# A change to a kernel

A Trainium2 kernel in Tile for eight cores. Each change is traced through the code before it is run; then its result is given, and at the end why.

## The inputs

From the reference program:

~~~python
D_MODEL = 1024
BATCH = 1
SEQ = 256
DEPTH = 1
N_HEADS = 8
HEAD_DIM = 128
ATTN_WIDTH = N_HEADS * HEAD_DIM
CONV_WIDTH = 1024
CONV_K = 3
MOBA_BLOCK = 256
MOBA_TOPK = 3
Q_CHUNK = 8
N_BUCKETS = 32
MAX_DISTANCE = 128
EPS = 1e-6
IN_WIDTHS = (ATTN_WIDTH, ATTN_WIDTH, ATTN_WIDTH, ATTN_WIDTH,
             CONV_WIDTH, CONV_WIDTH, CONV_WIDTH, CONV_WIDTH,
             D_MODEL, D_MODEL)
IN_COLS = sum(IN_WIDTHS)
IN_OFFSETS = tuple(int(o) for o in np.cumsum(IN_WIDTHS)[:-1])
kernel_name = "moba_shortconv_gated_hybrid_layer"
_drawn_inputs = setup_float32
def setup_float32(seed: int = 0) -> dict:
    key = jax.random.key(0)
    ks = jax.random.split(key, 13)
    nrm = jax.random.normal
    f32 = jnp.float32
    return {
        "x": nrm(ks[0], (BATCH, SEQ, D_MODEL), f32),
        "c": nrm(ks[1], (BATCH, D_MODEL), f32),
        "norm_g": 1.0 + 0.05 * nrm(ks[2], (DEPTH, D_MODEL), f32),
        "w_ada": 0.5 * D_MODEL ** -0.5 * nrm(ks[3], (DEPTH, D_MODEL, 3 * D_MODEL), f32),
        "b_ada": 0.1 * nrm(ks[4], (DEPTH, 3 * D_MODEL), f32),
        "w_in": D_MODEL ** -0.5 * nrm(ks[5], (DEPTH, D_MODEL, IN_COLS), f32),
        "conv_w": CONV_K ** -0.5 * nrm(ks[6], (DEPTH, CONV_K, CONV_WIDTH), f32),
        "w_o_attn": ATTN_WIDTH ** -0.5 * nrm(ks[7], (DEPTH, ATTN_WIDTH, D_MODEL), f32),
        "w_o_conv": CONV_WIDTH ** -0.5 * nrm(ks[8], (DEPTH, CONV_WIDTH, D_MODEL), f32),
        "w_out": D_MODEL ** -0.5 * nrm(ks[9], (DEPTH, D_MODEL, D_MODEL), f32),
        "rel_bias": 0.5 * nrm(ks[10], (N_BUCKETS, N_HEADS), f32),
        "final_g": 1.0 + 0.05 * nrm(ks[11], (D_MODEL,), f32),
    }
def setup_float32(seed=0):
    import zlib
    import numpy as np
    out = dict(_drawn_inputs(seed))
    spreads = {}
    factors = {'norm_g': 3.329, 'rel_bias': 4.818}
    for name, (base, spread) in spreads.items():
        noise = np.random.default_rng([zlib.crc32(name.encode()), seed]).standard_normal(out[name].shape)
        drawn = base * np.exp(spread * noise) if base else spread * noise
        out[name] = __import__('jax').numpy.asarray(drawn.astype(out[name].dtype))
    for name, factor in factors.items():
        out[name] = (out[name] * factor).astype(out[name].dtype)
    return out
def setup_inputs():
    return {k: jnp.asarray(v).astype(jnp.bfloat16) for k, v in setup_float32(0).items()}
~~~

## The kernel

This version passes the check below.

~~~python
import math
import ml_dtypes
import numpy as np
from concourse import bass, mybir
BF = mybir.dt.bfloat16
F32 = mybir.dt.float32
ALU = mybir.AluOpType
ACT = mybir.ActivationFunctionType
AX = mybir.AxisListType
MESH = ("core_a", "core_b", "hbm")
PAIR = ("core_a", "core_b")
MASK = -1.0e30
def input_shard_spec():
    return {
        "c": (None, MESH),
        "w_ada": (None, MESH, None),
        "conv_w": (None, None, PAIR),
        "w_o_attn": (None, PAIR, None),
        "w_o_conv": (None, PAIR, None),
        "w_out": (None, None, MESH),
        "rel_bias": (None, PAIR),
        "final_g": (MESH,),
    }
def _buckets(n):
    n = np.asarray(n)
    nf = np.maximum(n, 1).astype(np.float32)
    large = 16 + (np.log(nf / np.float32(16)) / np.float32(math.log(8.0)) * np.float32(16)).astype(np.int32)
    return np.where(n < 16, n, np.minimum(large, 31))
def _bucket_table():
    t = np.zeros((33, 384), np.float32)
    for j in range(384):
        if j <= 255:
            t[int(_buckets(255 - j)), j] = 1.0
        else:
            t[32, j] = MASK
    return t.astype(ml_dtypes.bfloat16)
def _role_table():
    t = np.zeros((2, 128, 4), np.float32)
    t[0, :, 0:3] = (1.0, 0.0, 128 ** -0.5)
    t[1, :, 0:3] = (0.0, 1.0, 1.0)
    t[1, 1:32, 3] = MASK
    t[1, 32, 3] = 1.0
    return t.reshape(256, 4)
def _after(tc, later, earlier, why):
    tc.add_manual_dep(
        later.ins,
        earlier.ins.name,
        mybir.DependencyInfo(mybir.DependencyClass.Sync, mybir.DependencyReason.DATA),
        reason=why,
    )
def kernel(tc, ins, outs):
    nc = tc.nc
    out = outs[0]
    V, S, G, T, SY = nc.vector, nc.scalar, nc.gpsimd, nc.tensor, nc.sync
    x, c, norm_g, w_ada, b_ada, w_in = (ins[k] for k in ("x", "c", "norm_g", "w_ada", "b_ada", "w_in"))
    conv_w, w_oa, w_oc, w_out = (ins[k] for k in ("conv_w", "w_o_attn", "w_o_conv", "w_out"))
    rel_bias, final_g = ins["rel_bias"], ins["final_g"]
    id_d = nc.inline_tensor(np.eye(128).astype(ml_dtypes.bfloat16), name="id_tab")
    oh_d = nc.inline_tensor(_bucket_table(), name="oh_tab")
    rev_d = nc.inline_tensor(np.ascontiguousarray(np.eye(128)[::-1]).astype(ml_dtypes.bfloat16), name="rev_tab")
    role_d = nc.inline_tensor(_role_table(), name="role_tab")
    groups = [list(range(8))]
    with (
        tc.sbuf_pool(name="sb", bufs=1) as sb,
        tc.psum_pool(name="ps", bufs=1) as ps,
    ):
        def bank(shape, dt, name):
            return ps.tile(shape, dt, name=name, tag="bank", bufs=8)
        def tile(shape, dt, name):
            return sb.tile(shape, dt, name=name)
        modp = tile([128, 16], F32, "modp")
        mod_all = tile([128, 8, 16], F32, "mod_all")
        gatep = tile([128, 8], F32, "gatep")
        gate_all = tile([128, 8, 8], F32, "gate_all")
        g_own = [tile([128, 256], BF, f"g_own{h}") for h in range(2)]
        yp = tile([128, 2, 8, 128], BF, "yp")
        y_all = [tile([128, 8, 128], BF, f"y_all{t}") for t in range(2)]
        m_own = [tile([128, 128], BF, f"m_own{t}") for t in range(2)]
        m_all = [tile([128, 8, 128], BF, f"m_all{t}") for t in range(2)]
        z_own = [tile([128, 65], F32, f"z_own{t}") for t in range(2)]
        z_all = [tile([128, 8, 65], F32, f"z_all{t}") for t in range(2)]
        shared = [t[:] for t in (mod_all, gate_all, *y_all, *m_all, *z_all)]
        with (
            tc.collective(replica_groups=groups, shared_outs=shared, sems=8) as cc,
            tc.manual_schedule(),
        ):
            def send(i, dst, src):
                cc.remote_dma_broadcast_einops(dst[:], src[:], remote_sem=cc.sems[i], repeat="R p f -> S p R f")
            def recv(i, dst):
                cc.wait_inc(cc.sems[i], 16, acquire=[dst[:]])
            S.preload_act_table_set("exp_and_others")
            wada = tile([128, 3072], BF, "wada")
            xt = tile([128, 2, 1024], BF, "xt")
            x_v = x[0].rearrange("(t p) d -> p t d", p=128)
            SY.dma_start(out=wada[:, 0:1024], in_=w_ada[0][:, 0:1024])
            SY.dma_start(out=xt[:, 0, :], in_=x_v[:, 0, :])
            SY.dma_start(out=xt[:, 1, :], in_=x_v[:, 1, :])
            SY.dma_start(out=wada[:, 1024:2048], in_=w_ada[0][:, 1024:2048])
            ccol = tile([128, 1], BF, "ccol")
            S.dma_start(out=ccol[:], in_=c[0].unsqueeze(1))
            brow = tile([1, 3072], BF, "brow")
            S.dma_start(out=brow[:], in_=b_ada[:, :])
            rows = tile([22, 128], BF, "rows")
            G.dma_start(out=rows[0:8, :], in_=norm_g[0].rearrange("(k p) -> k p", p=128))
            G.dma_start(out=rows[8:14, :], in_=conv_w[0].rearrange("j (h p) -> (j h) p", p=128))
            G.dma_start(out=rows[14:22, :], in_=b_ada[0][2048:3072].rearrange("(k p) -> k p", p=128))
            oh = tile([33, 384], BF, "oh")
            G.dma_start(out=oh[:], in_=oh_d[:, :])
            rel = tile([33, 2], BF, "rel")
            V.memset(rel[:], 1.0)
            G.dma_start(out=rel[0:32, :], in_=rel_bias[:, :])
            ident = tile([128, 128], BF, "ident")
            G.dma_start(out=ident[:], in_=id_d[:, :])
            rev = tile([128, 128], BF, "rev")
            G.dma_start(out=rev[:], in_=rev_d[:, :])
            pid = SY.partition_id()
            par = pid & 1
            blk = (pid >> 1) * 256
            w_v = w_in[0].rearrange("(k p) n -> p k n", p=128)
            slot_off = [par * 5120, par * 5120 + 1024, par * 2048 + 2048, par * 4096 + 3072]
            w4 = [None] * 4
            def load4(i):
                w4[i] = tile([128, 8, 256], BF, f"w4_{i}")
                return SY.dma_start(out=w4[i][:], in_=w_v[:, :, bass.ds(slot_off[i] + blk, 256)])
            role = tile([128, 4], F32, "role")
            SY.dma_start(out=role[:], in_=role_d[bass.ds(par * 128, 128), :])
            load4(0)
            warm = tile([128, 128], BF, "warm")
            V.memset(warm[:], 0.0)
            eps = tile([128, 1], F32, "eps")
            V.memset(eps[:], 1e-6)
            mhalf = tile([128, 1], F32, "mhalf")
            V.memset(mhalf[:], -0.5)
            quart = tile([1, 1], BF, "quart")
            V.memset(quart[:], 0.25)
            u = [tile([128, 258], BF, f"u{h}") for h in range(2)]
            for h in range(2):
                G.memset(u[h][:, 0:2], 0.0)
            pidv = V.partition_id()
            pwarm = bank([128, 512], F32, "pwarm")
            def spin(src):
                T.matmul(pwarm[:, 0 : src.shape[-1]], lhsT=warm[:], rhs=src, start=True, stop=True)
            for _ in range(3):
                spin(wada[:, 0:512])
            th = tile([128, 1], F32, "th")
            S.activation(th[:], ccol[:], ACT.Tanh, scale=0.5)
            sc = tile([128, 1], BF, "sc")
            V.scalar_tensor_tensor(out=sc[:], in0=th[:], scalar=1.0, in1=ccol[:], op0=ALU.add, op1=ALU.mult)
            pm = bank([128, 16], F32, "pm")
            def cols(dst, lo, n):
                i0 = None
                for b in range(n):
                    o = lo + b * 128
                    i = T.matmul(dst[:, b : b + 1], lhsT=wada[:, o : o + 128], rhs=sc[:], start=False, stop=True, skip_group_check=True)
                    i0 = i0 or i
                return i0
            def bias(dst, lo, n):
                for b in range(n):
                    o = lo + b * 128
                    T.matmul(
                        dst[:, b : b + 1], lhsT=brow[:, o : o + 128], rhs=quart[:],
                        start=(b == 0), stop=False, skip_group_check=True,
                    )
            bias(pm, 0, 16)
            cols(pm[:, 0:8], 0, 8)
            i_gate = cols(pm[:, 8:16], 1024, 8)
            spin(wada[:, 1536:1792])
            for i in (1, 3, 2):
                _after(tc, load4(i), i_gate, "keep the modulation exchange ahead of the weight stream")
            SY.dma_start(out=wada[:, 2048:3072], in_=w_ada[0][:, 2048:3072])
            wo = tile([128, 2, 1024], BF, "wo")
            with tc.If(par == 0) as cmp:
                SY.dma_start(out=wo[:], in_=w_oa[0].rearrange("(h p) n -> p h n", p=128))
            with cmp.Else():
                SY.dma_start(out=wo[:], in_=w_oc[0].rearrange("(h p) n -> p h n", p=128))
            wm = [tile([128, 8, 128], BF, f"wm{i}") for i in range(2)]
            for i in range(2):
                SY.dma_start(out=wm[i][:], in_=w_v[:, :, bass.ds(pid * 128 + 8192 + i * 1024, 128)])
            wout = tile([128, 8, 128], BF, "wout")
            SY.dma_start(out=wout[:], in_=w_out[0].rearrange("(k p) n -> p k n", p=128))
            fg = tile([128, 128], BF, "fg")
            SY.dma_start(out=fg[:], in_=final_g[:].unsqueeze(0).to_broadcast([128, 128]))
            junk = tile([128, 512], BF, "junk")
            junk2 = tile([128, 512], BF, "junk2")
            ms = [[tile([128, 1], F32, f"ms{t}{i}") for i in range(2)] for t in range(2)]
            mt = [tile([128, 1], F32, f"mt{t}") for t in range(2)]
            rs = [tile([128, 1], F32, f"rs{t}") for t in range(2)]
            xh = [tile([128, 1024], BF, f"xh{t}") for t in range(2)]
            for t in range(2):
                S.activation(junk[:], xt[:, t, 0:512], ACT.Square, scale=1.0 / 32.0, accum_out=ms[t][0][:])
                V.tensor_tensor_reduce(
                    out=junk2[:], in0=xt[:, t, 512:1024], in1=xt[:, t, 512:1024], scale=1.0 / 1024.0, scalar=1e-6,
                    op0=ALU.mult, op1=ALU.add, accum_out=ms[t][1][:],
                )
                V.tensor_tensor(out=mt[t][:], in0=ms[t][0][:], in1=ms[t][1][:], op=ALU.add)
                G.tensor_tensor(out=rs[t][:], in0=mt[t][:], in1=mhalf[:], op=ALU.pow)
            V.tensor_scalar(out=xh[0][:], in0=xt[:, 0, :], scalar1=rs[0][:], scalar2=None, op0=ALU.mult)
            V.tensor_scalar(out=modp[:], in0=pm[:], scalar1=0.5, scalar2=None, op0=ALU.mult)
            send(0, mod_all, modp)
            recv(0, mod_all)
            px = [bank([128, 4, 256], BF, f"px{i}") for i in range(3)]
            where = {0: (0, 0), 2: (0, 1), 4: (0, 2), 6: (0, 3), 1: (1, 0), 3: (1, 1), 5: (1, 2), 7: (2, 0)}
            prr = bank([128, 22], BF, "prr")
            def flip(t):
                for k in range(8):
                    b, i = where[k]
                    T.transpose(px[b][:, i, t * 128 : (t + 1) * 128], xh[t][:, k * 128 : (k + 1) * 128], ident[:])
            flip(0)
            erow = tile([1, 2, 384], BF, "erow")
            pe2 = [bank([1, 384], F32, f"pe{h}") for h in range(2)]
            relx = tile([33, 2], BF, "relx")
            V.tensor_scalar(
                out=relx[:], in0=rel[:], scalar1=role[0:33, 0:1], scalar2=role[0:33, 3:4], op0=ALU.mult, op1=ALU.add
            )
            for h in range(2):
                T.matmul(pe2[h][:], lhsT=relx[:, h : h + 1], rhs=oh[:], start=True, stop=True)
            for i in range(2):
                hs = slice(i * 512, (i + 1) * 512)
                V.tensor_scalar(out=xh[1][:, hs], in0=xt[:, 1, hs], scalar1=rs[1][:], scalar2=None, op0=ALU.mult)
            S.copy(erow[:, 0, :], pe2[0][:])
            S.copy(erow[:, 1, :], pe2[1][:])
            toep = tile([128, 2, 256], BF, "toep")
            for h, q in enumerate((S, G)):
                er = erow[:, h, :]
                q.dma_start(out=toep[:, h, :], in_=bass.AP(er.tensor, er.offset, [list(er.ap[0]), [1, 128], [1, 256]]))
            T.transpose(prr[:], rows[:], ident[0:22, 0:22])
            flip(1)
            spin(wada[:, 1536:1920])
            rt = tile([128, 22], F32, "rt")
            V.tensor_copy(out=rt[:], in_=prr[:])
            mods = tile([128, 16], F32, "mods")
            V.tensor_reduce(out=mods[:], in_=mod_all[:].rearrange("p r b -> p b r"), axis=AX.X, op=ALU.add)
            gs = tile([128, 8], F32, "gs")
            V.scalar_tensor_tensor(out=gs[:], in0=mods[:, 8:16], scalar=1.0, in1=rt[:, 0:8], op0=ALU.add, op1=ALU.mult)
            hT = [tile([128, 256], BF, f"hT{k}") for k in range(8)]
            for k in range(8):
                b, i = where[k]
                src = px[b][:, i, :]
                if b != 1:
                    V.tensor_scalar(
                        out=hT[k][:], in0=src, scalar1=gs[:, k : k + 1], scalar2=mods[:, k : k + 1],
                        op0=ALU.mult, op1=ALU.add,
                    )
                else:
                    S.activation(hT[k][:], src, ACT.Identity, scale=gs[:, k : k + 1], bias=mods[:, k : k + 1])
            taps = tile([128, 6], F32, "taps")
            V.tensor_scalar(out=taps[:], in0=rt[:, 8:14], scalar1=role[:, 1:2], scalar2=None, op0=ALU.mult)
            gb8 = tile([128, 8], F32, "gb8")
            V.tensor_scalar(out=gb8[:], in0=rt[:, 14:22], scalar1=0.25 * 0.125, scalar2=None, op0=ALU.mult)
            def proj(i, h, p=None, ks=range(8)):
                p = p or bank([128, 256], F32, f"pj{i}{h}")
                for k in ks:
                    T.matmul(
                        p[:], lhsT=w4[i][:, k, h * 128 : (h + 1) * 128], rhs=hT[k][:], start=(k == 0), stop=(k == 7)
                    )
                return p
            qT = [tile([128, 256], BF, f"qT{h}") for h in range(2)]
            kT = [tile([128, 256], BF, f"kT{h}") for h in range(2)]
            pq = [bank([128, 256], F32, f"pq{h}") for h in range(2)]
            for k in range(8):
                for h in range(2):
                    proj(0, h, pq[h], (k,))
            for h in range(2):
                S.activation(qT[h][:], pq[h][:], ACT.Copy, scale=role[:, 2:3])
            for h in range(2):
                p = proj(1, h)
                V.tensor_copy(out=kT[h][:], in_=p[:])
            xo = tile([128, 2, 128], BF, "xo")
            V.tensor_copy(out=xo[:], in_=xt[:, :, bass.ds(pidv * 128, 128)])
            pg = [bank([128, 256], F32, f"pg{h}") for h in range(2)]
            proj(3, 0, pg[0], range(0, 4))
            nmax = [tile([128, 1], F32, f"nmax{j}") for j in range(4)]
            ssum = [tile([128, 2], F32, f"ssum{h}") for h in range(2)]
            dp = tile([128, 4, 128], BF, "dp")
            pp = [tile([128, 384], BF, f"pp{h}") for h in range(2)]
            seg = ((0, 128), (128, 384))
            for h in range(2):
                for t in range(2):
                    a, b = seg[t]
                    w = b - a
                    j = 2 * h + t
                    pl = bank([128, 256], F32, f"pl{j}")
                    T.matmul(pl[:, 0:w], lhsT=qT[h][:, t * 128 : (t + 1) * 128], rhs=kT[h][:, 0:w], start=True, stop=False)
                    T.matmul(pl[:, 0:w], lhsT=rev[:], rhs=toep[:, h, 256 - w : 256], start=False, stop=True)
                    V.tensor_reduce(out=nmax[j][:], in_=pl[:, 0:w], axis=AX.X, op=ALU.max, negate=True)
                    S.activation(
                        pp[h][:, a:b], pl[:, 0:w], ACT.Exp, bias=nmax[j][:], accum_out=ssum[h][:, t : t + 1]
                    )
            proj(3, 0, pg[0], range(4, 8))
            tg = [tile([128, 256], BF, f"tg{h}") for h in range(2)]
            sg = [tile([128, 256], BF, f"sg{h}") for h in range(2)]
            def silu2(h):
                S.activation(tg[h][:], pg[h][:], ACT.Tanh, scale=0.5)
                V.scalar_tensor_tensor(out=sg[h][:], in0=tg[h][:], scalar=1.0, in1=pg[h][:], op0=ALU.add, op1=ALU.mult)
            y0 = [tile([128, 256], BF, f"y0{h}") for h in range(2)]
            def conv(h):
                V.tensor_tensor(out=u[h][:, 2:258], in0=qT[h][:], in1=kT[h][:], op=ALU.mult)
                V.tensor_scalar(
                    out=y0[h][:], in0=u[h][:, 2:258], scalar1=taps[:, 4 + h : 5 + h], scalar2=role[:, 0:1],
                    op0=ALU.mult, op1=ALU.add,
                )
                for j in (1, 0):
                    V.scalar_tensor_tensor(
                        out=y0[h][:], in0=u[h][:, j : j + 256], scalar=taps[:, 2 * j + h : 2 * j + h + 1], in1=y0[h][:],
                        op0=ALU.mult, op1=ALU.add,
                    )
            def norm(h):
                V.reciprocal(ssum[h][:], ssum[h][:])
                for t in range(2):
                    V.tensor_scalar(
                        out=dp[:, 2 * h + t, :], in0=ident[:], scalar1=ssum[h][:, t : t + 1], scalar2=None, op0=ALU.mult
                    )
            conv(0)
            norm(0)
            norm(1)
            silu2(0)
            V.tensor_tensor(out=sg[0][:], in0=sg[0][:], in1=y0[0][:], op=ALU.mult)
            conv(1)
            vv = [tile([128, 256], BF, f"vv{t}") for t in range(2)]
            for t in range(2):
                pv = bank([128, 256], F32, f"pv{t}")
                for k in range(8):
                    T.matmul(
                        pv[:], lhsT=hT[k][:, t * 128 : (t + 1) * 128], rhs=w4[2][:, k, :], start=(k == 0), stop=(k == 7)
                    )
                S.copy(vv[t][:], pv[:])
            pgt = bank([128, 8], F32, "pgt")
            for b in range(8):
                o = 2048 + b * 128
                T.matmul(pgt[:, b : b + 1], lhsT=wada[:, o : o + 128], rhs=sc[:], start=True, stop=True)
            V.scalar_tensor_tensor(out=gatep[:], in0=pgt[:], scalar=0.125, in1=gb8[:], op0=ALU.mult, op1=ALU.add)
            send(1, gate_all, gatep)
            recv(1, gate_all)
            proj(3, 1, pg[1], range(0, 4))
            pT = [tile([128, 384], BF, f"pT{h}") for h in range(2)]
            for h in range(2):
                pt = bank([128, 384], F32, f"pt{h}")
                for i in range(3):
                    T.matmul(
                        pt[:, i * 128 : (i + 1) * 128], lhsT=pp[h][:, i * 128 : (i + 1) * 128],
                        rhs=dp[:, 2 * h + (i > 0), :], start=True, stop=True,
                    )
                S.copy(pT[h][:], pt[:])
            proj(3, 1, pg[1], range(4, 8))
            pa = [bank([128, 256], F32, f"pa{h}") for h in range(2)]
            for h in range(2):
                hs = slice(h * 128, (h + 1) * 128)
                T.matmul(pa[h][:, 0:128], lhsT=vv[0][:, hs], rhs=pT[h][:, 0:128], start=True, stop=True)
                T.matmul(pa[h][:, 128:256], lhsT=vv[0][:, hs], rhs=pT[h][:, 128:256], start=True, stop=False)
                T.matmul(pa[h][:, 128:256], lhsT=vv[1][:, hs], rhs=pT[h][:, 256:384], start=False, stop=True)
            V.tensor_tensor(out=g_own[0][:], in0=pa[0][:], in1=sg[0][:], op=ALU.mult)
            silu2(1)
            V.tensor_tensor(out=sg[1][:], in0=sg[1][:], in1=y0[1][:], op=ALU.mult)
            V.tensor_tensor(out=g_own[1][:], in0=pa[1][:], in1=sg[1][:], op=ALU.mult)
            pmm = [bank([128, 256], F32, "pmm0")]
            def mproj(i, ks):
                for k in ks:
                    T.matmul(pmm[i][:], lhsT=wm[i][:, k, :], rhs=hT[k][:], start=(k == 0), stop=(k == 7))
            mproj(0, range(0, 4))
            yb = {}
            def ymm(b, h):
                if h == 0:
                    yb[b] = bank([128, 256], F32, f"yb{b}")
                T.matmul(yb[b][:], lhsT=wo[:, h, b * 128 : (b + 1) * 128], rhs=g_own[h][:], start=(h == 0), stop=(h == 1))
            for b in range(5):
                ymm(b, 0)
            mproj(0, range(4, 8))
            for b in range(8):
                if b >= 5:
                    ymm(b, 0)
                ymm(b, 1)
                src = yb[b][:].rearrange("p (t f) -> p t f", t=2)
                if b % 2 == 0:
                    V.tensor_copy(out=yp[:, :, b, :], in_=src)
                else:
                    S.copy(yp[:, :, b, :], src)
            for t in range(2):
                cc.remote_dma_broadcast_einops(
                    y_all[t][:], yp[:, t], remote_sem=cc.sems[2 + t], rearrange="R p S f -> S p R f"
                )
            for t in range(2):
                recv(2 + t, y_all[t])
            gcf = tile([128, 1], F32, "gcf")
            V.tensor_reduce(
                out=gcf[:], in_=gate_all[:].rearrange("p r b -> p b r")[:, bass.ds(pidv, 1), :], axis=AX.X, op=ALU.add
            )
            gcol = tile([128, 1], BF, "gcol")
            V.tensor_copy(out=gcol[:], in_=gcf[:])
            pgb = bank([128, 128], F32, "pgb")
            T.matmul(pgb[:], lhsT=gcol[:].to_broadcast([128, 128]), rhs=ident[:], start=True, stop=True)
            gb = tile([128, 128], BF, "gb")
            S.copy(gb[:], pgb[:])
            wog = tile([128, 8, 128], BF, "wog")
            V.tensor_tensor(out=wog[:], in0=wout[:], in1=gb[:].unsqueeze(1).to_broadcast([128, 8, 128]), op=ALU.mult)
            tm = tile([128, 2, 256], BF, "tm")
            pmm.append(bank([128, 256], F32, "pmm1"))
            mproj(1, range(8))
            for i in range(2):
                i_tm = S.activation(tm[:, i, :], pmm[i][:], ACT.Tanh, scale=0.5)
            _after(tc, S.preload_act_table(ACT.Sqrt), i_tm, "table for the final norm")
            for t in range(2):
                ts = slice(t * 128, (t + 1) * 128)
                py = bank([128, 2, 128], F32, f"py{t}")
                for o in range(2):
                    for j in range(4):
                        T.matmul(
                            py[:, o, :], lhsT=ident[:], rhs=y_all[t][:, 2 * j + o, :], start=(j == 0), stop=(j == 3)
                        )
                mm = tile([128, 2, 128], BF, f"mm{t}")
                V.scalar_tensor_tensor(out=mm[:], in0=tm[:, :, ts], scalar=1.0, in1=py[:], op0=ALU.add, op1=ALU.mult)
                V.tensor_tensor(out=m_own[t][:], in0=mm[:, 0, :], in1=mm[:, 1, :], op=ALU.add)
                send(4 + t, m_all[t], m_own[t])
            for t in range(2):
                recv(4 + t, m_all[t])
            for t in range(2):
                p = bank([128, 128], F32, f"pz{t}")
                T.matmul(p[:], lhsT=ident[:], rhs=xo[:, t, :], start=True, stop=False)
                for k in range(8):
                    T.matmul(p[:], lhsT=m_all[t][:, k, :], rhs=wog[:, k, :], start=False, stop=(k == 7))
                V.tensor_tensor(out=z_own[t][:].bitcast(BF)[:, 0:128], in0=p[:], in1=fg[:], op=ALU.mult)
                S.activation(junk[:, 0:128], p[:], ACT.Square, scale=1.0 / 32.0, accum_out=z_own[t][:, 64:65])
                send(6 + t, z_all[t], z_own[t])
            for t in range(2):
                recv(6 + t, z_all[t])
            out_v = out[0].rearrange("(t p) (r f) -> p t r f", p=128, f=128)
            fs = [tile([128, 1], F32, f"fs{t}") for t in range(2)]
            ob = [tile([128, 8, 128], BF, f"ob{t}") for t in range(2)]
            def scale_out(t):
                V.tensor_scalar(
                    out=ob[t][:], in0=z_all[t][:].bitcast(BF)[:, :, 0:128], scalar1=fs[t][:], scalar2=None, op0=ALU.mult
                )
                SY.dma_start(out=out_v[:, t], in_=ob[t][:])
            for t in range(2):
                V.tensor_reduce(out=fs[t][:], in_=z_all[t][:, :, 64], axis=AX.X, op=ALU.add)
                S.activation(fs[t][:], fs[t][:], ACT.Sqrt, bias=eps[:])
                if t == 0:
                    V.reciprocal(fs[0][:], fs[0][:])
            scale_out(0)
            V.reciprocal(fs[1][:], fs[1][:])
            scale_out(1)
~~~

## The check

Each version is built for the chip and then run in the instruction-level simulator with its race detector on. The run must end, and the outputs must be finite and agree with the reference within bounds. A version can fail by a data race, a semaphore race, a deadlock, NaN or inf, wrong values, a read of memory that it has not written, or a refusal by the build. The simulator fills memory that was never written with NaN and refuses most reads of bytes that still belong to an earlier tile. Tile gives a tile its slot at its first write; tiles of one tag take their slots in the order in which the code first writes them, while other ready work may be reordered; a deadlock over slots is found when the kernel is built.

## Change 1, to the kernel above

~~~diff
--- before.py
+++ after.py
@@ -55,9 +55,7 @@
     x, c, norm_g, w_ada, b_ada, w_in = (ins[k] for k in ("x", "c", "norm_g", "w_ada", "b_ada", "w_in"))
     conv_w, w_oa, w_oc, w_out = (ins[k] for k in ("conv_w", "w_o_attn", "w_o_conv", "w_out"))
     rel_bias, final_g = ins["rel_bias"], ins["final_g"]
-    id_d = nc.inline_tensor(np.eye(128).astype(ml_dtypes.bfloat16), name="id_tab")
     oh_d = nc.inline_tensor(_bucket_table(), name="oh_tab")
-    rev_d = nc.inline_tensor(np.ascontiguousarray(np.eye(128)[::-1]).astype(ml_dtypes.bfloat16), name="rev_tab")
     role_d = nc.inline_tensor(_role_table(), name="role_tab")
     groups = [list(range(8))]
     with (
@@ -100,6 +98,18 @@
             S.dma_start(out=ccol[:], in_=c[0].unsqueeze(1))
             brow = tile([1, 3072], BF, "brow")
             S.dma_start(out=brow[:], in_=b_ada[:, :])
+            ones = tile([128, 128], BF, "ones")
+            V.memset(ones[:], 1.0)
+            ident = tile([128, 128], BF, "ident")
+            G.affine_select(
+                out=ident[:], in_=ones[:], pattern=[[-1, 128]], compare_op=ALU.is_equal, fill=0.0,
+                base=0, channel_multiplier=1,
+            )
+            rev = tile([128, 128], BF, "rev")
+            G.affine_select(
+                out=rev[:], in_=ones[:], pattern=[[1, 128]], compare_op=ALU.is_equal, fill=0.0,
+                base=-127, channel_multiplier=1,
+            )
             rows = tile([22, 128], BF, "rows")
             G.dma_start(out=rows[0:8, :], in_=norm_g[0].rearrange("(k p) -> k p", p=128))
             G.dma_start(out=rows[8:14, :], in_=conv_w[0].rearrange("j (h p) -> (j h) p", p=128))
@@ -109,10 +119,6 @@
             rel = tile([33, 2], BF, "rel")
             V.memset(rel[:], 1.0)
             G.dma_start(out=rel[0:32, :], in_=rel_bias[:, :])
-            ident = tile([128, 128], BF, "ident")
-            G.dma_start(out=ident[:], in_=id_d[:, :])
-            rev = tile([128, 128], BF, "rev")
-            G.dma_start(out=rev[:], in_=rev_d[:, :])
             pid = SY.partition_id()
             par = pid & 1
             blk = (pid >> 1) * 256
@@ -164,9 +170,50 @@
             bias(pm, 0, 16)
             cols(pm[:, 0:8], 0, 8)
             i_gate = cols(pm[:, 8:16], 1024, 8)
-            spin(wada[:, 1536:1792])
+            junk = tile([128, 512], BF, "junk")
+            junk2 = tile([128, 512], BF, "junk2")
+            ms = [[tile([128, 1], F32, f"ms{t}{i}") for i in range(2)] for t in range(2)]
+            mt = [tile([128, 1], F32, f"mt{t}") for t in range(2)]
+            rs = [tile([128, 1], F32, f"rs{t}") for t in range(2)]
+            xh = [tile([128, 1024], BF, f"xh{t}") for t in range(2)]
+            for t in range(2):
+                S.activation(junk[:], xt[:, t, 0:512], ACT.Square, scale=1.0 / 32.0, accum_out=ms[t][0][:])
+                V.tensor_tensor_reduce(
+                    out=junk2[:], in0=xt[:, t, 512:1024], in1=xt[:, t, 512:1024], scale=1.0 / 1024.0, scalar=1e-6,
+                    op0=ALU.mult, op1=ALU.add, accum_out=ms[t][1][:],
+                )
+                V.tensor_tensor(out=mt[t][:], in0=ms[t][0][:], in1=ms[t][1][:], op=ALU.add)
+                G.tensor_tensor(out=rs[t][:], in0=mt[t][:], in1=mhalf[:], op=ALU.pow)
+            V.tensor_scalar(out=xh[0][:], in0=xt[:, 0, :], scalar1=rs[0][:], scalar2=None, op0=ALU.mult)
+            relx = tile([33, 2], BF, "relx")
+            V.tensor_scalar(
+                out=relx[:], in0=rel[:], scalar1=role[0:33, 0:1], scalar2=role[0:33, 3:4], op0=ALU.mult, op1=ALU.add
+            )
+            V.tensor_scalar(out=modp[:], in0=pm[:], scalar1=0.5, scalar2=None, op0=ALU.mult)
+            send(0, mod_all, modp)
+            recv(0, mod_all)
+            for i in range(2):
+                hs = slice(i * 512, (i + 1) * 512)
+                V.tensor_scalar(out=xh[1][:, hs], in0=xt[:, 1, hs], scalar1=rs[1][:], scalar2=None, op0=ALU.mult)
+            px = [bank([128, 4, 256], BF, f"px{i}") for i in range(3)]
+            where = {0: (0, 0), 2: (0, 1), 4: (0, 2), 6: (0, 3), 1: (1, 0), 3: (1, 1), 5: (1, 2), 7: (2, 0)}
+            prr = bank([128, 22], BF, "prr")
+            def flip(t, ks=range(8)):
+                for k in ks:
+                    b, i = where[k]
+                    T.transpose(px[b][:, i, t * 128 : (t + 1) * 128], xh[t][:, k * 128 : (k + 1) * 128], ident[:])
+            flip(0, (0, 1, 2, 3))
+            erow = tile([2, 384], BF, "erow")
+            pe2 = bank([2, 384], F32, "pe2")
+            T.matmul(pe2[:], lhsT=relx[:], rhs=oh[:], start=True, stop=True)
+            flip(0, (4, 5, 6, 7))
+            i_row = S.copy(erow[:], pe2[:])
+            toep = tile([128, 2, 256], BF, "toep")
+            for h in range(2):
+                er = erow[h : h + 1, :]
+                S.dma_start(out=toep[:, h, :], in_=bass.AP(er.tensor, er.offset, [list(er.ap[0]), [1, 128], [1, 256]]))
             for i in (1, 3, 2):
-                _after(tc, load4(i), i_gate, "keep the modulation exchange ahead of the weight stream")
+                _after(tc, load4(i), i_row if i == 2 else i_gate, "keep the modulation exchange ahead of the weight stream")
             SY.dma_start(out=wada[:, 2048:3072], in_=w_ada[0][:, 2048:3072])
             wo = tile([128, 2, 1024], BF, "wo")
             with tc.If(par == 0) as cmp:
@@ -180,51 +227,8 @@
             SY.dma_start(out=wout[:], in_=w_out[0].rearrange("(k p) n -> p k n", p=128))
             fg = tile([128, 128], BF, "fg")
             SY.dma_start(out=fg[:], in_=final_g[:].unsqueeze(0).to_broadcast([128, 128]))
-            junk = tile([128, 512], BF, "junk")
-            junk2 = tile([128, 512], BF, "junk2")
-            ms = [[tile([128, 1], F32, f"ms{t}{i}") for i in range(2)] for t in range(2)]
-            mt = [tile([128, 1], F32, f"mt{t}") for t in range(2)]
-            rs = [tile([128, 1], F32, f"rs{t}") for t in range(2)]
-            xh = [tile([128, 1024], BF, f"xh{t}") for t in range(2)]
-            for t in range(2):
-                S.activation(junk[:], xt[:, t, 0:512], ACT.Square, scale=1.0 / 32.0, accum_out=ms[t][0][:])
-                V.tensor_tensor_reduce(
-                    out=junk2[:], in0=xt[:, t, 512:1024], in1=xt[:, t, 512:1024], scale=1.0 / 1024.0, scalar=1e-6,
-                    op0=ALU.mult, op1=ALU.add, accum_out=ms[t][1][:],
-                )
-                V.tensor_tensor(out=mt[t][:], in0=ms[t][0][:], in1=ms[t][1][:], op=ALU.add)
-                G.tensor_tensor(out=rs[t][:], in0=mt[t][:], in1=mhalf[:], op=ALU.pow)
-            V.tensor_scalar(out=xh[0][:], in0=xt[:, 0, :], scalar1=rs[0][:], scalar2=None, op0=ALU.mult)
-            V.tensor_scalar(out=modp[:], in0=pm[:], scalar1=0.5, scalar2=None, op0=ALU.mult)
-            send(0, mod_all, modp)
-            recv(0, mod_all)
-            px = [bank([128, 4, 256], BF, f"px{i}") for i in range(3)]
-            where = {0: (0, 0), 2: (0, 1), 4: (0, 2), 6: (0, 3), 1: (1, 0), 3: (1, 1), 5: (1, 2), 7: (2, 0)}
-            prr = bank([128, 22], BF, "prr")
-            def flip(t):
-                for k in range(8):
-                    b, i = where[k]
-                    T.transpose(px[b][:, i, t * 128 : (t + 1) * 128], xh[t][:, k * 128 : (k + 1) * 128], ident[:])
-            flip(0)
-            erow = tile([1, 2, 384], BF, "erow")
-            pe2 = [bank([1, 384], F32, f"pe{h}") for h in range(2)]
-            relx = tile([33, 2], BF, "relx")
-            V.tensor_scalar(
-                out=relx[:], in0=rel[:], scalar1=role[0:33, 0:1], scalar2=role[0:33, 3:4], op0=ALU.mult, op1=ALU.add
-            )
-            for h in range(2):
-                T.matmul(pe2[h][:], lhsT=relx[:, h : h + 1], rhs=oh[:], start=True, stop=True)
-            for i in range(2):
-                hs = slice(i * 512, (i + 1) * 512)
-                V.tensor_scalar(out=xh[1][:, hs], in0=xt[:, 1, hs], scalar1=rs[1][:], scalar2=None, op0=ALU.mult)
-            S.copy(erow[:, 0, :], pe2[0][:])
-            S.copy(erow[:, 1, :], pe2[1][:])
-            toep = tile([128, 2, 256], BF, "toep")
-            for h, q in enumerate((S, G)):
-                er = erow[:, h, :]
-                q.dma_start(out=toep[:, h, :], in_=bass.AP(er.tensor, er.offset, [list(er.ap[0]), [1, 128], [1, 256]]))
+            flip(1)
             T.transpose(prr[:], rows[:], ident[0:22, 0:22])
-            flip(1)
             spin(wada[:, 1536:1920])
             rt = tile([128, 22], F32, "rt")
             V.tensor_copy(out=rt[:], in_=prr[:])
@@ -265,6 +269,13 @@
             for h in range(2):
                 p = proj(1, h)
                 V.tensor_copy(out=kT[h][:], in_=p[:])
+            y0 = [tile([128, 256], BF, f"y0{h}") for h in range(2)]
+            for h, e in ((0, V), (1, G)):
+                e.tensor_tensor(out=u[h][:, 2:258], in0=qT[h][:], in1=kT[h][:], op=ALU.mult)
+            S.activation(y0[0][:], u[0][:, 2:258], ACT.Identity, scale=taps[:, 4:5], bias=role[:, 0:1])
+            G.tensor_scalar(
+                out=y0[1][:], in0=u[1][:, 2:258], scalar1=taps[:, 5:6], scalar2=role[:, 0:1], op0=ALU.mult, op1=ALU.add
+            )
             xo = tile([128, 2, 128], BF, "xo")
             V.tensor_copy(out=xo[:], in_=xt[:, :, bass.ds(pidv * 128, 128)])
             pg = [bank([128, 256], F32, f"pg{h}") for h in range(2)]
@@ -292,30 +303,25 @@
             def silu2(h):
                 S.activation(tg[h][:], pg[h][:], ACT.Tanh, scale=0.5)
                 V.scalar_tensor_tensor(out=sg[h][:], in0=tg[h][:], scalar=1.0, in1=pg[h][:], op0=ALU.add, op1=ALU.mult)
-            y0 = [tile([128, 256], BF, f"y0{h}") for h in range(2)]
-            def conv(h):
-                V.tensor_tensor(out=u[h][:, 2:258], in0=qT[h][:], in1=kT[h][:], op=ALU.mult)
-                V.tensor_scalar(
-                    out=y0[h][:], in0=u[h][:, 2:258], scalar1=taps[:, 4 + h : 5 + h], scalar2=role[:, 0:1],
+            def tap(eng, h, j):
+                eng.scalar_tensor_tensor(
+                    out=y0[h][:], in0=u[h][:, j : j + 256], scalar=taps[:, 2 * j + h : 2 * j + h + 1], in1=y0[h][:],
                     op0=ALU.mult, op1=ALU.add,
                 )
-                for j in (1, 0):
-                    V.scalar_tensor_tensor(
-                        out=y0[h][:], in0=u[h][:, j : j + 256], scalar=taps[:, 2 * j + h : 2 * j + h + 1], in1=y0[h][:],
-                        op0=ALU.mult, op1=ALU.add,
-                    )
+            tap(V, 0, 1)
+            tap(V, 0, 0)
+            tap(G, 1, 1)
+            tap(G, 1, 0)
             def norm(h):
                 V.reciprocal(ssum[h][:], ssum[h][:])
                 for t in range(2):
                     V.tensor_scalar(
                         out=dp[:, 2 * h + t, :], in0=ident[:], scalar1=ssum[h][:, t : t + 1], scalar2=None, op0=ALU.mult
                     )
-            conv(0)
             norm(0)
             norm(1)
             silu2(0)
             V.tensor_tensor(out=sg[0][:], in0=sg[0][:], in1=y0[0][:], op=ALU.mult)
-            conv(1)
             vv = [tile([128, 256], BF, f"vv{t}") for t in range(2)]
             for t in range(2):
                 pv = bank([128, 256], F32, f"pv{t}")
@@ -400,14 +406,14 @@
             _after(tc, S.preload_act_table(ACT.Sqrt), i_tm, "table for the final norm")
             for t in range(2):
                 ts = slice(t * 128, (t + 1) * 128)
-                py = bank([128, 2, 128], F32, f"py{t}")
+                mm = tile([128, 2, 128], BF, f"mm{t}")
                 for o in range(2):
+                    py = bank([128, 128], F32, f"py{o}{t}")
                     for j in range(4):
-                        T.matmul(
-                            py[:, o, :], lhsT=ident[:], rhs=y_all[t][:, 2 * j + o, :], start=(j == 0), stop=(j == 3)
-                        )
-                mm = tile([128, 2, 128], BF, f"mm{t}")
-                V.scalar_tensor_tensor(out=mm[:], in0=tm[:, :, ts], scalar=1.0, in1=py[:], op0=ALU.add, op1=ALU.mult)
+                        T.matmul(py[:], lhsT=ident[:], rhs=y_all[t][:, 2 * j + o, :], start=(j == 0), stop=(j == 3))
+                    V.scalar_tensor_tensor(
+                        out=mm[:, o, :], in0=tm[:, o, ts], scalar=1.0, in1=py[:], op0=ALU.add, op1=ALU.mult
+                    )
                 V.tensor_tensor(out=m_own[t][:], in0=mm[:, 0, :], in1=mm[:, 1, :], op=ALU.add)
                 send(4 + t, m_all[t], m_own[t])
             for t in range(2):
~~~

### Trace

1. Hunks in order.
- H1: removes the DRAM tables `id_d` and `rev_d`.
- H2: new SBUF tile `ones` [128,128] bf16; `ident` and `rev` are built by `G.affine_select`.
- H3: removes the two GpSimd DMAs into `ident` and `rev`.
- H4: drops one `spin`; moves the norm block, `relx`, `send(0)`/`recv(0)` and the `xh[1]` scaling ahead of the weight loads; splits `flip(0)`; `pe2` becomes one bank [2,384], `erow` [2,384]; both `toep` DMAs go on S; `load4(2)` depends on `i_row`.
- H5: removes the old copy of that block; `flip(1)` now precedes the `prr` transpose.
- H6: `y0` and the `u` products move up; head 1 goes to GpSimd, the first tap of head 0 to ScalarE.
- H7: `conv` becomes `tap`; `tap(G,1,1)` and `tap(G,1,0)` issue `scalar_tensor_tensor` on GpSimd.
- H8: `py` becomes four banks [128,128] of tag "bank".

2. H1 to H3, values. The select compares `base + channel_multiplier*p + step*f` with zero. For `ident` this is p − f, zero on the diagonal. For `rev` it is −127 + p + f: p=0 gives f=127, p=64 gives f=63, p=127 gives f=0, which matches `np.eye(128)[::-1]`. The meaning of the arguments is read from their names; the Trainium skill does not say. `V.memset(ones[:], 1.0)` precedes both reads, and all operands lie in SBUF. No later line names `id_d` or `rev_d`.

3. H4, writers before readers. `relx` reads `rel` (memset, then the DMA of rows 0:32) and `role`, both written above the hunk. `xt`, `mhalf` and `oh` are likewise written earlier. `modp` reads `pm` after the second `cols`. `junk` is still defined before its late use at `junk[:, 0:128]`.

4. H4, `pe2`. `lhsT=relx[:]` is [33,2] and `rhs=oh[:]` is [33,384], so the output is [2,384] fp32, 1536 bytes a partition, inside one 2 KiB bank. Row h equals the old `pe2[h]`. `S.copy(erow[:], pe2[:])` starts at partition 0 on both sides.

5. H4, `toep`. Does the hand-built pattern stay inside `erow`? Dim 0 is one partition h; the later dims are [1,128] and [1,256], so the highest element is 127+255 = 382, below 384. No later dim steps a whole row. The source repeats elements, which the Trainium skill, page "DMA: Bandwidth & Descriptors", allows for a source, and it takes the partition from dim 0 only. For h=1 the read starts at partition 1, columns 0 to 382, all written by the copy. The destination names each element once.

6. H4, cycles of waits. `load4(2)` on the sync queue waits on `i_row`. `i_row` needs the `pe2` matmul, behind `flip(0,(0,1,2,3))` in program order; these need `xh[0]`, `ident`, `relx` and `oh`. `role` is loaded by `SY.dma_start(out=role[:]...)`, issued before `load4(0)`, and `xt` earlier still. None of these inputs sits behind `load4(2)`. `recv(0)` needs each peer's `send(0)`, whose source is `modp`. That chain does not touch the held loads, so no cycle forms. Semaphore use is unchanged: `cc.sems[0]`, wait for 16.

7. Slots of tag "bank", eight, first phase. First writes run `pwarm`, `pm`, `px0` (k=0), `px1` (k=1), `pe2`, `px2` (k=7), `prr`: seven. `pq0` takes the eighth. `pq1` needs a release: `pm` is free after `modp`, `pe2` after `i_row`, `pwarm` after the last `spin`. All of these are written earlier in the code than the `pq` matmuls. The demand is one slot lower than before.

8. H5. `flip(1)` reads `xh[1]`, both halves now written in H4. The `px` columns 0:128 come from the two parts of `flip(0)`, k=0..3 and k=4..7, and columns 128:256 from `flip(1)`, all before `hT` reads. The `pe2` matmul between the parts clears bits only in its own bank.

9. H6. `u[h][:, 2:258]` is written before `y0` reads it, and columns 0:2 come from `G.memset`. The old first tap for h=0 was `u*taps[:,4] + role[:,0]`; the activation computes `scale*in + bias` with `taps[:, 4:5]` and `role[:, 0:1]`, both fp32 columns, the form already used for `hT`. For h=1 the old index 4+h = 5 matches `taps[:, 5:6]`. `qT[1]`, `kT[1]` and `u[1]` are in SBUF, so the bar on GpSimd touching PSUM is respected. On ScalarE the neighbours are Copy and Exp; the Trainium skill, page "ScalarE: Activation LUTs", puts identity in every table set.

10. H7, indices and order. `tap(V,0,1)` uses column 2 and `u[:,1:257]`; `tap(V,0,0)` column 0 and `u[:,0:256]`; `tap(G,1,1)` column 3; `tap(G,1,0)` column 1. These equal the old `2*j+h`. The GpSimd chain reads and writes `y0[1]` partition by partition, so each core reads only its own partitions. `sg[1] * y0[1]` comes later in the code, and the tile's dependence orders it.

11. H7, legality. Is `scalar_tensor_tensor` an instruction GpSimd executes? All uses in the passing code are on `V`; GpSimd there runs only DMA, `memset` and `tensor_tensor`. The Trainium skill, page "GPSIMD Engine Reference", names DMA, `memset`, `tensor_copy`, `tensor_tensor`, `iota`, gathers and a partition reduce for that engine, and describes its opcodes as entries of a software kernel table. It names no fused form of two tensors and a per-partition scalar. The page neither permits nor forbids it, so this suspicion does not close. The engine is fixed by the printed lines `tap(G, 1, 1)` and `tap(G, 1, 0)`, and a refusal would come at build, on every schedule. `G.tensor_scalar` and `G.affine_select` carry a smaller form of the same doubt, having a single tensor input.

12. H8. Trip t=0, o=0: four matmuls with `start=(j == 0)` sum `y_all[0][:, 0,2,4,6]` into `py00`, read into `mm[:,0,:]`. Trip o=1 sums rows 1,3,5,7. The last trip, `py11`, is the same on `y_all[1]`. Both halves of `mm` are written before `m_own`. Each `py` is released by its one reader; `pmm0` and `pmm1` are released by `tm` above the loop, so slots remain. The vector op takes one PSUM input.

13. Weighing. Values, first writes, slots and waits all close in steps 2 to 10 and 12, so a race, deadlock or wrong value is not forecast. The one open point is step 11, the two-tensor fused instruction placed on GpSimd, which no line or passing use supports. It would be met at build, before any simulation. The forecast is a refusal by the build at `tap(G, 1, 1)`; if that instruction is accepted, the version passes, with the partition-1 read of `erow` as the next riskiest access, closed by `S.copy(erow[:], pe2[:])`.

Verdict before the run: the build refuses it (chance of passing: 36 in 100).

### Result

The version was refused by the build.

~~~text
ValueError: I-410: Engine Pool is invalid for TensorScalarPtr instruction. Must be DVE. A scalar_tensor_tensor runs only on the Vector engine (DVE), and the compiler refuses the program. Use nc.vector.scalar_tensor_tensor
~~~

## Trying a fix

Step 11 found this fault: the message's Pool and TensorScalarPtr are the `scalar_tensor_tensor` that `tap(G, 1, 1)` issues, and `tap(G, 1, 0)` repeats it. Both need DVE; the other Pool instructions can stay, since none is that form.

~~~diff
--- before.py
+++ after.py
@@ -311,6 +311,6 @@
             tap(V, 0, 1)
             tap(V, 0, 0)
-            tap(G, 1, 1)
-            tap(G, 1, 0)
+            tap(V, 1, 1)
+            tap(V, 1, 0)
             def norm(h):
                 V.reciprocal(ssum[h][:], ssum[h][:])
~~~

With both calls on `V`, no `scalar_tensor_tensor` is left on Pool; indices and arithmetic are unchanged. The first Vector tap of head 1 now waits for Pool's `G.tensor_scalar`, whose inputs are written earlier, so no cycle forms and no bank is added. The remaining risk is a fault that the refusal hid: the pointer scalars of that `G.tensor_scalar`, or the `is_equal` of `G.affine_select`. Both seem more likely accepted than not. Chance of passing: 81 in 100.

The patched version passed the check.

The run confirms that these two taps build and compute correctly on `V`; it does not test each other hunk alone, and the patched version was not run on a chip. The patch cures the fault. It gives up GpSimd's share of head 1's last two taps, which now stand on `V` before `norm(0)`. A `G.tensor_scalar` into a spare tile followed by a `G.tensor_tensor` add is another possible mend, not run.

## Why change 1 failed

The deciding rule is that a `scalar_tensor_tensor` runs only on the Vector engine. It comes from the message.

In the kernel before the change, the same taps ran as `V.scalar_tensor_tensor` inside `conv`. The engine written in that line protected them; `def tap(eng, h, j)` left the choice to each call.

On a chip. The build refuses this version, so no program exists and nothing reaches a chip.

The trace in hindsight. The forecast of a refusal was right, and step 11 decided it. It rested on a suspicion, and the message supplies the rule.

Step 2 read the `affine_select` arguments from their names. The patched version keeps both calls and passes, which bears out their legality and values in the simulator. It also keeps the partition-1 read of `erow`, the four `py` banks and `G.tensor_tensor` on `u[1]`. The smaller doubt on `G.tensor_scalar` is settled too for the check: the form with `scalar2=role[:, 0:1]` stays and is accepted.

To carry over. When a change moves work from VectorE to GpSimd, or makes the engine a parameter of a helper, check each instruction at each call against the engine it lands on: `scalar_tensor_tensor` builds only on the Vector engine.
